# A change to a kernel

A Trainium2 kernel in Tile. Each change is traced through the code before it is run; then its result is given, and at the end why.

## The inputs

From the reference program:

~~~python
D_MODEL = 1024
BATCH = 1
SEQ = 256
DEPTH = 2
CHUNK = 64
Q_BLOCK = 128
HEAD_DIM = 64
ATTN_HEADS = D_MODEL // 128
CONV_GROUPS = D_MODEL // 256
HGRN_HEADS = D_MODEL // 256
CONV_WIDTH = 3
ATTN_W = ATTN_HEADS * HEAD_DIM
CONV_C = CONV_GROUPS * HEAD_DIM
HGRN_W = HGRN_HEADS * HEAD_DIM
D_MIX = ATTN_W + CONV_C + HGRN_W
IN_SIZES = (ATTN_W, ATTN_W, ATTN_W, ATTN_HEADS,
            CONV_C, CONV_C, CONV_C,
            HGRN_W, HGRN_W, HGRN_W, HGRN_W)
D_IN = sum(IN_SIZES)
IN_SPLITS = [int(v) for v in np.cumsum(IN_SIZES)[:-1]]
D_FF = (7 * D_MODEL) // 2
N_EXPERTS = 8
TOP_K = 2
N_DENSE = (DEPTH + 1) // 2
N_MOE = DEPTH // 2
EPS = 1e-6
FORGET_BIAS_MEAN = 3.0
MASK_VALUE = -1e30
MASK_LOG_DECAY = -1e4
TINY = 1e-30
kernel_name = "hybrid_fox_shortconv_hgrn2_moe"
_drawn_inputs = setup_inputs
def setup_inputs(seed: int = 0) -> dict:
    key = jax.random.key(seed)
    ks = jax.random.split(key, 24)
    f32 = jnp.float32
    nrm = lambda k, shape, s: jax.random.normal(k, shape, f32) * s
    return {
        "x": nrm(ks[0], (BATCH, SEQ, D_MODEL), 1.0),
        "norm_mix": 1.0 + nrm(ks[1], (DEPTH, D_MODEL), 0.02),
        "w_in": nrm(ks[2], (DEPTH, D_MODEL, D_IN), D_MODEL ** -0.5),
        "attn_f_bias": FORGET_BIAS_MEAN + nrm(ks[3], (DEPTH, ATTN_HEADS), 0.1),
        "q_norm_gain": 1.0 + nrm(ks[4], (DEPTH, HEAD_DIM), 0.02),
        "k_norm_gain": 1.0 + nrm(ks[5], (DEPTH, HEAD_DIM), 0.02),
        "conv_w": nrm(ks[6], (DEPTH, CONV_WIDTH, CONV_C), CONV_WIDTH ** -0.5),
        "hgrn_lb_logits": nrm(ks[7], (DEPTH, HGRN_W), 0.1),
        "mix_out_gain": 1.0 + nrm(ks[8], (DEPTH, D_MIX), 0.02),
        "w_out": nrm(ks[9], (DEPTH, D_MIX, D_MODEL), D_MIX ** -0.5),
        "norm_ffn": 1.0 + nrm(ks[10], (DEPTH, D_MODEL), 0.02),
        "ffn_w_gate": nrm(ks[11], (N_DENSE, D_MODEL, D_FF), D_MODEL ** -0.5),
        "ffn_w_up": nrm(ks[12], (N_DENSE, D_MODEL, D_FF), D_MODEL ** -0.5),
        "ffn_w_down": nrm(ks[13], (N_DENSE, D_FF, D_MODEL), D_FF ** -0.5),
        "moe_router_w": nrm(ks[14], (N_MOE, D_MODEL, N_EXPERTS), D_MODEL ** -0.5),
        "moe_router_b": nrm(ks[15], (N_MOE, N_EXPERTS), 0.01),
        "moe_w_gate": nrm(ks[16], (N_MOE, N_EXPERTS, D_MODEL, D_FF), D_MODEL ** -0.5),
        "moe_w_up": nrm(ks[17], (N_MOE, N_EXPERTS, D_MODEL, D_FF), D_MODEL ** -0.5),
        "moe_w_down": nrm(ks[18], (N_MOE, N_EXPERTS, D_FF, D_MODEL), D_FF ** -0.5),
    }
def setup_inputs(seed=0):
    import zlib
    import numpy as np
    out = dict(_drawn_inputs(seed))
    spreads = {}
    factors = {'hgrn_lb_logits': 7.13, 'moe_router_b': 14.768, 'k_norm_gain': 2.909}
    for name, (base, spread) in spreads.items():
        noise = np.random.default_rng([zlib.crc32(name.encode()), seed]).standard_normal(out[name].shape)
        drawn = base * np.exp(spread * noise) if base else spread * noise
        out[name] = __import__('jax').numpy.asarray(drawn.astype(out[name].dtype))
    for name, factor in factors.items():
        out[name] = (out[name] * factor).astype(out[name].dtype)
    return out
~~~

## The kernel

This version passes the check below. Parts that the changes do not touch are left out, as marked.

~~~python
from contextlib import ExitStack
import concourse.bass as bass
import concourse.tile as tile
from concourse import mybir
F32 = mybir.dt.float32
F32R = mybir.dt.float32r
BF16 = mybir.dt.bfloat16
I32 = mybir.dt.int32
U32 = mybir.dt.uint32
AF = mybir.ActivationFunctionType
ALU = mybir.AluOpType
AX = mybir.AxisListType
PSUM = bass.MemoryType.PSUM
P = 128
D = 1024
T = 256
KT = D // P
# ... lines 18 to 34 left out
SM_FB = 76
SM_WF = 78
SM_WR = 206
SM_N = 270
class Stream:
    def __init__(self, nc, raw, parts):
# ... lines 41 to 43 left out
        self.src, self.raw, self.hi, self.lo = [], {}, {}, {}
# ... lines 45 to 49 left out
    def more(self, raw, until=None):
# ... lines 51 to 69 left out
    def part(self, n, parts, name):
# ... lines 71 to 73 left out
        if not h:
            parts[i] = self.parts.tile([P, 2048], F32R, name=name, bufs=dict(whi=HI_BUFS, wlo=LO_BUFS)[name])
# ... lines 76 to 78 left out
        s = slice(0, a) if wide else slice(h * a // 2, (h + 1) * a // 2)
        return v[:, s], parts[i][:, s]
    def high(self):
# ... lines 82 to 84 left out
        if hi is not None:
            self.nc.scalar.activation(hi, x, AF.Copy)
    def low(self):
# ... lines 88 to 90 left out
        x, lo = self.part(self.n_lo, self.lo, "wlo")
        self.n_lo += 1
        if lo is not None:
            a = lo.shape[1]
            self.nc.vector.tensor_tensor(lo, x, self.hi[i][:, h * a:(h + 1) * a].bitcast(F32), ALU.subtract)
# ... lines 96 to 99 left out
    def get(self, c, h):
# ... lines 101 to 108 left out
        return self.hi[i][:, q * n:(q + 1) * n], self.lo[i][:, q * n:(q + 1) * n]
class Kern:
    def __init__(self, tc, ctx, d):
        self.tc, self.nc, self.d = tc, tc.nc, d
        self.const = ctx.enter_context(tc.tile_pool(name="const", bufs=1))
        self.res = ctx.enter_context(tc.tile_pool(name="res", bufs=1))
        self.raw = ctx.enter_context(tc.tile_pool(name="rawp", bufs=RAW_BUFS))
        parts = ctx.enter_context(tc.tile_pool(name="parts", bufs=1))
        self.blocks = ctx.enter_context(tc.tile_pool(name="blocks", bufs=1))
        self.tags = self.TAGS
        self.banks_pool = tc.tile_pool(name="banks", bufs=1, space=PSUM)
        self.banks = self.banks_pool.__enter__()
        self.st = Stream(self.nc, self.raw, parts)
        self.bg = []
    stage = "all"
    TAGS = dict(z=3, lv=2, S=3)
    MOE_TAGS = dict(z=2, lv=2, ls=2, S=2)
    def block(self, i, dt=F32):
        return self.blocks.tile([P, 2048], dt, name=f"b{i}")
    def bank(self, tag="S"):
        return self.banks.tile([P, 512], F32, name=tag, bufs=self.tags[tag])
    def bank2(self, tag="S"):
        return self.bank(tag).rearrange("p (j t) -> p j t", j=2)
    def tick(self, n=1):
        for _ in range(n):
            if self.bg:
                self.bg.pop(0)()
    def load_x(self):
        nc = self.nc
        self.xT = self.res.tile([P, KT, T], F32, name="xT")
        xv = self.d["xt"].rearrange("(k p) t -> p k t", p=P)
        self.sm = self.const.tile([P, SM_N], F32, name="sm")
        nc.sync.dma_start(self.sm, self.d["small"])
# ... lines 142 to 151 stand in the diff
        nc.vector.memset(self.ones, 1.0 / D)
        self.ones1 = c.tile([P, 1], F32, name="ones1")
        nc.vector.memset(self.ones1, 1.0 / D)
        self.eps = c.tile([P, 1], F32, name="eps")
        nc.vector.memset(self.eps, EPS)
        nc.gpsimd.iota(jp, pattern=[[1, P]], base=0, channel_multiplier=-1)
        self.ident = c.tile([P, P], F32, name="ident")
        nc.vector.tensor_scalar(self.ident, jp, 0.0, None, ALU.is_equal)
        def later():
            self.identb = m.tile([P, P], BF16, name="identb")
            nc.vector.tensor_scalar(self.identb, jp, 0.0, None, ALU.is_equal)
            self.causal = m.tile([P, P], BF16, name="causal")
            nc.vector.tensor_scalar(self.causal, jp, 0.0, -1e30, ALU.is_gt, ALU.mult)
            self.before = c.tile([P, P], BF16, name="before")
            nc.vector.tensor_scalar(self.before, jp, 0.0, None, ALU.is_gt)
            self.onesb = c.tile([P, P], BF16, name="onesb")
            nc.gpsimd.memset(self.onesb, 1.0)
            nc.gpsimd.iota(it, pattern=[[-2, KT], [1, 16]], base=0, channel_multiplier=0)
            self.E = m.tile([P, KT, 16], F32, name="E")
            nc.vector.tensor_scalar(self.E[0:64], it[0:64], 0.0, 1.0 / 64, ALU.is_equal, ALU.mult)
            nc.vector.tensor_scalar(self.E[64:P], it[64:P], 1.0, 1.0 / 64, ALU.is_equal, ALU.mult)
            nc.gpsimd.iota(itb, pattern=[[2, KT], [1, 2], [0, 64]], base=0, channel_multiplier=-1)
            self.B = m.tile([48, KT, P], F32R, name="B")
            nc.gpsimd.memset(self.B.bitcast(F32), 0.0)
            for o in (0, 32):
                nc.vector.tensor_scalar(self.B[o:o + 16].rearrange("p k c -> p (k c)"),
                                        itb.rearrange("p k a b -> p (k a b)"), 0.0, None, ALU.is_equal)
            self.rr = []
            for i in range(2):
                t = m.tile([48, T], F32R, name=f"rr{i}")
                nc.gpsimd.memset(t.bitcast(F32), 0.0)
# ... lines 183 to 203 stand in the diff
            self.lmask = {}
            nc.gpsimd.memset(onesf, 1.0)
            for w in (1, 2, 4, 8, 16, 32, 64):
                n = 64 // w
                mk = m.tile([P, 64], F32, name=f"lm{w}")
                nc.gpsimd.affine_select(mk, onesf, pattern=[[-2 * w, n], [0, w]], compare_op=ALU.is_ge,
                                        fill=0.0, base=0, channel_multiplier=1)
                nc.gpsimd.affine_select(mk, mk, pattern=[[2 * w, n], [0, w]], compare_op=ALU.is_gt,
                                        fill=0.0, base=w, channel_multiplier=-1)
                self.lmask[w] = mk
            lg = self.sm[:, SM_LB:SM_LB + 4].rearrange("p (l c) -> p l c", l=2)
# ... lines 215 to 217 left out
            for l in range(2):
                nc.vector.tensor_tensor(ex[:, l], lg[:, l], mx, ALU.subtract)
            nc.scalar.activation(ex, ex, AF.Exp)
            sm = lbt[:, 2:4]
            nc.vector.tensor_tensor(sm, ex[:, 0], ex[:, 1], ALU.add)
            nc.vector.reciprocal(sm, sm)
            pr = lbt[:, 8:12].rearrange("p (l c) -> p l c", l=2)
            for l in range(2):
                nc.vector.tensor_tensor(pr[:, l], ex[:, l], sm, ALU.mult)
            self.lb = m.tile([P, 2, 2], F32, name="lb")
            self.omlb = m.tile([P, 2, 2], F32, name="omlb")
            nc.vector.tensor_tensor(self.lb[:, 0], pr[:, 0], pr[:, 0], ALU.subtract)
            nc.vector.tensor_tensor(self.lb[:, 1], pr[:, 0], pr[:, 1], ALU.add)
            nc.vector.tensor_tensor(self.lb[:, 1], self.lb[:, 1], pr[:, 0], ALU.subtract)
            nc.vector.tensor_scalar(self.omlb, self.lb, -1.0, 1.0, ALU.mult, ALU.add)
        return later
    def rstd(self, a, y, t):
        nc = self.nc
        nc.scalar.activation(t, a, AF.Ln, bias=self.eps[:a.shape[0]])
        nc.scalar.activation(y, t, AF.Exp, scale=-0.5)
# ... lines 238 to 240 left out
    def split_x(self, col, k, hk):
        nc = self.nc
        hi = hk.tile([P, T], F32R, name="hi")
        lo = hk.tile([P, T], F32R, name="lo")
        g = self.sm[:, col + k:col + k + 1]
        nc.scalar.activation(hi, self.xT[:, k], AF.Copy, scale=g)
        nc.vector.scalar_tensor_tensor(lo, self.xT[:, k], g, hi.bitcast(F32), ALU.mult, ALU.subtract)
        return hi, lo
# ... lines 249 to 252 left out
    def token_scale(self, tmp, out):
# ... lines 254 to 262 left out
        ms = self.bank("lv")
        nc.tensor.matmul(ms[:, :T], self.ones, s[:, 0], start=True, stop=True)
        R = out.tile([P, T], F32, name="R", bufs=1)
        self.rstd(ms[:, :T], R, out.tile([P, T], F32, name="rs_t", bufs=1))
        pt = self.bank("lv")
        for t in range(2):
            nc.tensor.transpose(pt[:, t * P:(t + 1) * P], R[:, t * P:(t + 1) * P], self.ident)
        rt = out.tile([P, 2], F32, name="rt", bufs=1)
        nc.vector.tensor_copy(rt, pt[:, :T].rearrange("p (t q) -> p t q", t=2)[:, :, 0])
        return R, rt
    def chunk(self, c, h, banks, ticks=1):
        def part(p, bank):
            wh, wl = self.st.get(c, p)
            for n, (o, cols, *tok) in enumerate(bank):
                for i in range(2):
                    hi, lo = h[2 * p + i]
                    f, e = p + i + n == 0, p == 3 and i == 1
                    if tok:
                        ts, = tok
                        ops = ((hi[:, ts], wh[:, i, cols]), (hi[:, ts], wl[:, i, cols]), (lo[:, ts], wh[:, i, cols]))
                    else:
                        ops = ((wh[:, i, cols], hi), (wh[:, i, cols], lo), (wl[:, i, cols], hi))
                    for m, (a, b) in enumerate(ops):
                        self.mm(o, a, b, f and m == 0, e and m == 2)
        for p in (0, 1):
            for bank in banks:
                part(p, bank)
            self.tick(ticks)
        for bank in banks:
            for p in (2, 3):
                part(p, bank)
            self.tick(ticks)
    def chunk_t(self, c, h, tiles=4, ticks=1):
        z = [self.bank2("z") for _ in range(tiles // 2)]
        self.chunk(c, h, [[(z[b][:, j], slice((2 * b + j) * P, (2 * b + j + 1) * P)) for j in range(2)]
                          for b in range(tiles // 2)], ticks)
        return z
    def mm(self, out, lhsT, rhs, start, stop):
        self.nc.tensor.matmul(out, lhsT, rhs, start=start, stop=stop, skip_group_check=True)
    def head_scale(self, a, pool, by=None):
# ... lines 303 to 305 left out
        r = pool.tile([P, T], F32, name="rs_y", bufs=1)[:16]
        self.rstd(a, r, pool.tile([P, T], F32, name="rs_t", bufs=1)[:16])
        if by is not None:
            nc.vector.tensor_tensor(r, r, by, ALU.mult)
        nc.scalar.activation(rr[0:16], r, AF.Copy)
        nc.vector.tensor_tensor(rr[32:48], r, rr[0:16].bitcast(F32), ALU.subtract)
# ... lines 312 to 322 left out
    def mixer(self, l, plan, h, hk, next_col):
        nc, tc = self.nc, self.tc
        with ExitStack() as ctx:
            ta = ctx.enter_context(tc.tile_pool(name="mx_ta", bufs=3))
            tl = ctx.enter_context(tc.tile_pool(name="mx_tl", bufs=2))
            to = ctx.enter_context(tc.tile_pool(name="mx_to", bufs=2))
            sml = ctx.enter_context(tc.tile_pool(name="mx_sml", bufs=4))
            return self.mixer_body(l, plan, h, hk, next_col, ta, tl, to, sml)
    def mixer_body(self, l, plan, h, hk, next_col, ta, tl, to, sml):
        nc = self.nc
        tmp = lambda: ta.tile([P, 2, T], F32, name="t2")
        wide = lambda a: a[:, None, :].to_broadcast([P, 2, T])
        flat = lambda a: a.rearrange("p c t -> p (c t)")
        even_odd = (slice(0, 64), slice(64, P))
# ... lines 337 to 348 stand in the diff
        wp, wq = b0[:, 0], b0[:, 1]
        R = rt = R2 = None
        def scales():
            nonlocal R, rt, R2
            R, rt = self.token_scale(tmp, sml)
            R2 = sml.tile([P, T], F32, name="R2", bufs=1)
            nc.vector.tensor_tensor(R2, R, R, ALU.mult)
        self.bg = [scales, forget_weights] + late
        z = self.chunk_t(plan["rqf"], h)
        rq, rk, rg, rv = (part(b1, i, 2) for i in (0, 2, 4, 6))
        nc.vector.tensor_tensor(rq, z[0], wide(R), ALU.mult)
        sf = tl.tile([P, 2, T], F32, name="ee")
        nc.vector.tensor_tensor(sf, z[1], wide(R), ALU.mult)
        zi, zg = self.bank2("z"), self.bank2("z")
        self.chunk(plan["rig"], h, [[(zg[:, j], slice(T + j * P, T + (j + 1) * P)) for j in range(2)],
                                    [(zi[:, t], slice(0, T), toks[t]) for t in range(2)]])
        nc.vector.tensor_tensor(rg, zg, wide(R), ALU.mult)
        sq, sg = tmp(), tmp()
        nc.scalar.activation(rk, sf, AF.Sigmoid, scale=-1.0)
        nc.scalar.activation(sf, sf, AF.Sigmoid)
        nc.scalar.activation(sq, rq, AF.Sigmoid)
        nc.scalar.activation(sg, rg, AF.Sigmoid)
        table = self.log_exp()
        for t in range(2):
            nc.scalar.activation(rv[:, t], zi[:, t], AF.Copy, scale=rt[:, t:t + 1])
        nc.vector.tensor_tensor(rq, rq, sq, ALU.mult)
        nc.vector.tensor_tensor(rg, rg, sg, ALU.mult)
        pf = self.bank()[:, :T]
        for k in range(KT):
# ... lines 378 to 400 stand in the diff
                lb, om = self.lb[:, l, c:c + 1], self.omlb[:, l, c:c + 1]
                nc.vector.tensor_scalar(sf[:, c], sf[:, c], om, lb, ALU.mult, ALU.add)
                nc.vector.tensor_scalar(rk[:, c], rk[:, c], om, None, ALU.mult)
            la = tl.tile([P, 2, T], F32, name="ee")
            nc.vector.tensor_scalar(la, sf, 1e-30, 2.0 ** 50, ALU.max, ALU.mult)
            nc.vector.tensor_scalar(la, la, 1.0, None, ALU.min)
            nc.vector.tensor_scalar(sf, sf, 2.0 ** -50, None, ALU.max)
            with self.tc.issue_after(table.ins):
                nc.scalar.activation(sf, sf, AF.Ln)
# ... lines 410 to 413 left out
        A = b2[:, 0:4 * T].rearrange("p (u g s) -> p u g s", u=2, g=4)
        X = b2[:, 6 * T:8 * T].rearrange("p (u c t) -> p u c t", u=2, c=2)
        def diagonal():
            pd = [self.bank("lv") for _ in range(2)]
            for g in range(4):
                ts, c = toks[g // 2], g % 2
                for u, r in enumerate(even_odd):
                    self.mm(pd[u][:, g * P:(g + 1) * P], rk[r, c, ts], rq[r, c, ts], True, True)
            for u in range(2):
                nc.vector.tensor_tensor(A[:, u], pd[u].rearrange("p (g s) -> p g s", g=4),
                                        self.ident[:, None, :].to_broadcast([P, 4, P]), ALU.mult)
        mv = [to.tile([P, 2, 2, 2, 64], F32, name="on") for _ in range(2)]
        for t in mv:
            nc.gpsimd.memset(t, 0.0)
        def level(m):
# ... lines 429 to 432 left out
            nc.vector.tensor_tensor(zv[:, :, 0], ref, cv[:, :, 0], ALU.subtract)
            if m < P:
                nc.vector.tensor_tensor(zv[:, :, 1], cv[:, :, 1], ref, ALU.subtract)
                nc.scalar.activation(zz, zz, AF.Exp)
            else:
                nc.scalar.activation(zv[:, :, 0], zv[:, :, 0], AF.Exp)
                nc.scalar.activation(zv[:, :, 1], cv[:, :, 1], AF.Exp)
            nc.vector.tensor_tensor(zv[:, :, 0], zv[:, :, 0], kv[:, :, 0], ALU.mult)
            if m == P:
                nc.vector.tensor_tensor(zv[:, :, 1], zv[:, :, 1], qv[:, :, 1], ALU.mult)
                pl = [self.bank("lv")[:, :T] for _ in range(2)]
                for c in range(2):
                    for u, r in enumerate(even_odd):
                        self.mm(pl[u][:, c * P:(c + 1) * P], zz[r, c, 0:P], zz[r, c, P:T], True, True)
                for u in range(2):
                    nc.scalar.activation(X[:, u], pl[u].rearrange("p (c t) -> p c t", c=2), AF.Copy)
                return
            mv.reverse()
            for u, r in enumerate(even_odd):
                out = mv[0][:, u].rearrange("p c t (n m) -> p (c t n) m", m=m)
                nc.vector.tensor_tensor(out[r], zv[r, :, 1], qv[r, :, 1], ALU.mult)
            pl = self.bank("lv").rearrange("p (g u s) -> p g u s", g=4, u=2)
            for g in range(4):
                self.mm(pl[:, g], zz[:, g % 2, toks[g // 2]], mv[0][:, :, g % 2, g // 2], True, True)
# ... lines 457 to 471 left out
        def hgrn_out():
            po = self.bank2("lv")
            for n in range(4):
                u, c = n % 2, n // 2
                r, vs = even_odd[u], slice(n * 64, n * 64 + 64)
                self.mm(po[r, c, 0:P], rv[:, 0, vs], A[:, u, c], True, True)
                self.mm(po[r, c, P:T], rv[:, 0, vs], X[:, u, c], True, False)
                self.mm(po[r, c, P:T], rv[:, 1, vs], A[:, u, 2 + c], False, True)
            nc.scalar.activation(yr, po, AF.Copy)
        def out_norm(k, y):
            s = to.tile([P, 2, T], F32, name="on")
            nc.scalar.activation(s, y, AF.Square)
            ms = self.bank("lv")[:16, :T]
            for j in range(2):
                self.mm(ms, self.E[:, k + j], s[:, j], j == 0, j == 1)
            rr = self.head_scale(ms, sml)
            pb = self.bank2("lv")
            for j in range(2):
                self.mm(pb[:, j], self.B[:, k + j], rr, True, True)
            if k == 6:
                nc.vector.tensor_tensor(y, y, rg, ALU.mult)
            yn = to.tile([P, 2, T], F32, name="on")
            for j in range(2):
                g = self.sm[:, SM_GOUT + 8 * l + k + j:SM_GOUT + 8 * l + k + j + 1]
                nc.vector.scalar_tensor_tensor(yn[:, j], y[:, j], g, pb[:, j], ALU.mult, ALU.mult)
                hi = hk.tile([P, T], F32R, name="hi")
                lo = hk.tile([P, T], F32R, name="lo")
                nc.scalar.activation(hi, yn[:, j], AF.Copy)
                nc.vector.tensor_tensor(lo, yn[:, j], hi.bitcast(F32), ALU.subtract)
                yh[k + j] = (hi, lo)
        self.bg = [decays, diagonal] + [lambda m=m: level(m) for m in (1, 2, 4, 8, 16, 32, 64, 128)]
        av = part(b3, 4, 4).rearrange("p (t a) c -> p t (a c)", t=2)
        zv = [self.bank("z"), self.bank("z")]
        self.chunk(plan["v"], h, [[(zv[t], slice(0, 512), toks[t])] for t in range(2)])
        for t in range(2):
            nc.scalar.activation(av[:, t], zv[t], AF.Copy, scale=rt[:, t:t + 1])
        b0 = self.block(0)
        qn, kn = part(b0, 0, 4), part(b0, 4, 4)
        ms = self.bank()[:16, :T]
        for i, w in enumerate((qn, kn)):
            z = self.chunk_t(plan["qk"[i]], h)
            g = self.sm[:, SM_GK + l:SM_GK + l + 1] if i else self.gq8[:, l:l + 1]
            for b in range(2):
                s = tmp()
                nc.scalar.activation(s, z[b], AF.Square)
                nc.scalar.activation(w[:, 2 * b:2 * b + 2], z[b], AF.Copy, scale=g)
                for j in range(2):
                    n = 4 * i + 2 * b + j
                    self.mm(ms, self.E[:, n], s[:, j], n == 0, n == 7)
        a = sml.tile([16, T], F32, name="rs_a", bufs=1)
        nc.vector.tensor_tensor(a, ms, R2[:16], ALU.mult)
        forget()
        rr = self.head_scale(a, sml, R[:16])
        for j in range(0, 8, 2):
            pb = self.bank2()
            for i in range(2):
                self.mm(pb[:, i], self.B[:, j + i], rr, True, True)
# ... lines 529 to 581 stand in the diff
        cx, cb = tmp(), tmp()
        nc.vector.tensor_tensor(cx, z[0], wide(R2), ALU.mult)
        nc.vector.tensor_tensor(cb, z[1], wide(R), ALU.mult)
        zc, = self.chunk_t(plan["cc"], h, 2, 2)
        u = ta.tile([P, 2, T + 2], F32, name="u", tag="t2")
        nc.vector.memset(u[:, :, 0:2], 0.0)
        nc.vector.tensor_tensor(u[:, :, 2:], zc, cx, ALU.mult)
        yc = cum
        cw = lambda j, c: self.sm[:, SM_CONV + 6 * l + 2 * j + c:SM_CONV + 6 * l + 2 * j + c + 1]
        for c in range(2):
# ... lines 592 to 595 left out
        self.tick(len(self.bg))
        out_norm(4, yc)
        over(2)
        out_norm(2, ya[:, 2:4])
        over(3)
        z = [self.bank2(t) for t in ("z", "z", "z", "S")]
# ... lines 602 to 606 left out
    def project(self, z, c, x, first, last):
        def part(r, b):
            wh, wl = self.st.get(c, r)
            hi, lo = x[r]
            for j in (2 * b, 2 * b + 1):
                o, s = z[b][:, j % 2], slice(j * P, (j + 1) * P)
                self.mm(o, wh[:, 0, s], hi, first and r == 0 and j % 2 == 0, False)
                self.mm(o, wh[:, 0, s], lo, False, False)
                self.mm(o, wl[:, 0, s], hi, False, last and r == 3)
# ... lines 616 to 619 left out
    def residual_bank(self, z, b):
        k = slice(2 * b, 2 * b + 2)
# ... lines 622 to 630 left out
    def plan_swiglu(self, wg, wu, wd):
# ... lines 632 to 634 left out
        for b in range(NB + 1):
            if b < NB:
                c = slice(b * 512, (b + 1) * 512)
# ... lines 638 to 643 left out
    def ffn(self, plan, h, hk, next_col):
        nc, tc = self.nc, self.tc
        g, u, dn = plan
        with ExitStack() as ctx:
            sml = ctx.enter_context(tc.tile_pool(name="ff_sml", bufs=1))
            tp = ctx.enter_context(tc.tile_pool(name="ff_tmp", bufs=4))
            R = None
            def up(b):
                nonlocal R
                zg = self.chunk_t(g[b], h)
                if b == 0:
                    s = self.block(0).rearrange("p (n c t) -> p n c t", n=4, c=2)
                    s = [s[:, n] for n in range(4)]
                    R, _ = self.token_scale(lambda: s.pop(0), sml)
                Rb = R[:, None, :].to_broadcast([P, 2, T])
# ... lines 659 to 667 left out
                for i in range(2):
# ... lines 669 to 672 left out
                    nc.scalar.activation(ah, a, AF.Copy)
                    nc.vector.tensor_tensor(al, a, ah.bitcast(F32), ALU.subtract)
# ... lines 675 to 677 left out
            def down(b, a):
                if b == 0:
                    y.extend(self.bank2(t) for t in ("S", "S", "S", "lv"))
# ... lines 681 to 687 left out
    def plan_moe(self, j):
        d = self.d
        more = [(r, b) for r in range(NBIG) for b in range(NB)]
        less = [(r, b) for r in range(NBIG, NE) for b in range(NB)]
        blocks, more = more[:LEAD], more[LEAD:]
        for i, x in enumerate(less):
# ... lines 694 to 696 left out
        steps = [(k, i - j) for i in range(n + 2) for j, k in enumerate("gud") if 0 <= i - j < n]
# ... lines 698 to 708 left out
        for kind, i in steps:
            r, b = blocks[i]
            if kind != "d":
                w = d["moe_w_gate" if kind == "g" else "moe_w_up"]
                halves = (half(w, r, q, 4, slice(b * 512, (b + 1) * 512)) for q in (0, 4))
            else:
                halves = (half(d["moe_w_down"], r, 4 * b + q, 2, slice(0, D)) for q in (0, 2))
# ... lines 716 to 718 left out
    def moe(self, l, plan, z):
        nc, tc = self.nc, self.tc
        blocks, steps, plan = plan
        with ExitStack() as ctx:
            big = ctx.enter_context(tc.tile_pool(name="me_big", bufs=1))
            xps = [ctx.enter_context(tc.tile_pool(name=f"me_x{i}", bufs=1)) for i in range(5)]
            yp = ctx.enter_context(tc.tile_pool(name="me_y", bufs=1))
            xbuf = lambda i: xps[i].tile([P, 2, KT, P], F32R, name=f"x{i}")
# ... lines 727 to 737 left out
            order = big.tile([P, NE], I32, name="order")
            over = big.tile([P, 1], I32, name="over")
            iot = big.tile([P, P], F32, name="iot")
            nc.gpsimd.iota(iot, pattern=[[1, P]], base=1, channel_multiplier=0,
                           allow_small_or_imprecise_dtypes=True)
            iot2 = iot[:, None, 0:64].to_broadcast([P, 2, 64])
            both = big.tile([P, 64], F32, name="both")
            nc.vector.tensor_tensor(both, self.ident[:, 0:64], self.ident[:, 64:P], ALU.add)
            S = big.tile([P, 2, 2, P], F32R, name="S")
            S2 = big.tile([P, 2, NE - 1 - NBIG, P], F32R, name="S2")
            def select(where, i, r):
                for t in range(2):
                    nc.vector.tensor_scalar(S[:, t, i], iot, where[:, t, r:r + 1], None, ALU.is_equal)
            def select2(r):
                for t in range(2):
                    out = S2[:, t, r - NBIG] if r < NE - 1 else S[:, t, 1]
                    nc.vector.tensor_scalar(out.rearrange("p (a b) -> p a b", a=2), iot2, rslot[:, t, r:r + 1], None,
                                            ALU.is_equal)
            sTs, xs, acts, ys = {}, {}, {}, {}
            def rows(k, n, rhs):
                pg = self.bank()
                for j in range(2):
                    for t in range(2):
                        self.mm(pg[:, j * T:(j + 1) * T], (hth, htl)[n][:, t, (k + j) * P:(k + j + 1) * P], rhs(t),
                                t == 0, t == 1)
                return pg
            def back(Sm, i, r):
                pt = self.bank()
                for t in range(2):
                    nc.tensor.transpose(pt[:, t * P:(t + 1) * P], Sm[:, t, i].bitcast(F32), self.ident)
                for t in range(2):
                    self.mm(pt[:, 2 * P:2 * P + 2], Sm[:, t, i].bitcast(F32), rgates[:, t, r], t == 0, t == 1)
                sT = tp.tile([P, T], F32R, name="sT", bufs=4)
                gs = tp.tile([P, 2], F32, name="gs", bufs=4)
                nc.scalar.activation(sT, pt[:, 0:2 * P], AF.Copy)
                nc.vector.tensor_copy(gs, pt[:, 2 * P:2 * P + 2])
                sTs[r] = (sT, gs)
            def gather(ranks):
                for r, x in ranks:
                    xs[r] = xbuf(x) if r < NBIG else xbuf(x)[:, 0]
                def step(k, n):
                    pv = rows(k, n, lambda t: S[:, t].rearrange("p a b -> p (a b)"))
                    pv = pv.rearrange("p (j a b) -> p j a b", j=2, a=2)
                    for i, (r, _) in enumerate(ranks):
                        if r >= NBIG:
                            nc.scalar.activation(xs[r][:, k:k + 2, n * 64:(n + 1) * 64], pv[:, :, i, 0:64], AF.Copy)
                            continue
                        dst = xs[r][:, n, k:k + 2]
                        if r > 0 or n == 0:
                            nc.scalar.activation(dst, pv[:, :, i], AF.Copy)
                        else:
                            nc.vector.tensor_copy(dst, pv[:, :, i])
                return [lambda k=k, n=n: step(k, n) for k in range(0, KT, 2) for n in range(2)]
            def gather2():
# ... lines 792 to 794 left out
                def step(k, n):
                    pv = rows(k, n, lambda t: S2[:, t, :, 0:64])
                    pv = pv.rearrange("p (j a b) -> p a j b", j=2, a=4)
                    for m in range(2):
                        nc.scalar.activation(pair[m][:, :, k:k + 2, n * 64:(n + 1) * 64], pv[:, 2 * m:2 * m + 2],
                                             AF.Copy)
                return [lambda k=k, n=n: step(k, n) for k in range(0, KT, 2) for n in range(2)]
            order_of = {getattr(mybir.EngineType, n) for n in ("PE", "Activation", "DVE")}
            ctx.enter_context(tc.manual_schedule(engines=order_of))
            with tc.tile_pool(name="me_route", bufs=1) as rp:
# ... lines 805 to 820 left out
            self.banks = ctx.enter_context(tc.tile_pool(name="mbanks", bufs=1, space=PSUM))
# ... lines 822 to 844 left out
            def turn(r, a, extra=None):
                pt = self.bank()
                if r < NBIG:
                    for q in range(4):
                        nc.tensor.transpose(pt[:, q * P:(q + 1) * P], a[0][:, q * P:(q + 1) * P], self.ident)
                    ah, al = (tp.tile([P, 4, P], F32R, name=n) for n in ("ah", "al"))
                    pv = pt.rearrange("p (r s) -> p r s", r=4)
                    nc.scalar.activation(ah, pv, AF.Copy)
                    nc.vector.tensor_tensor(al, pv, ah.bitcast(F32), ALU.subtract)
                    return ah, al
                pv = pt.rearrange("p (m r s) -> p m r s", m=2, r=4)
                for m in range(2):
                    for q in range(4):
                        self.mm(pv[:, m, q], a[m][:, q * P:(q + 1) * P], both, True, True)
                ac = tp.tile([P, 4, 64], F32, name="al")
                nc.scalar.activation(ac, pv[:, 0], AF.Silu)
                nc.vector.tensor_tensor(ac, ac, pv[:, 1], ALU.mult)
                x = tp.tile([P, 4, P], F32R, name="ah") if extra is None else xbuf(extra)[:, 0, 0:4]
                nc.scalar.activation(x[:, :, 0:64], ac, AF.Copy)
                nc.vector.tensor_tensor(x[:, :, 64:P], ac, x[:, :, 0:64].bitcast(F32), ALU.subtract)
                return x,
# ... lines 866 to 958 left out
            self.overflow(xbuf(4), xbuf(0), tp, ybuf, S, slot, room, gates, rgates, over, hth, htl, iot)
    def route(self, l, z, rp, ybuf, hth, htl, gates, rgates, slot, rslot, room, order, over, iot):
        nc = self.nc
        h = rp.tile([P, KT, T], F32, name="h32")
        plT = rp.tile([NE, T], F32, name="plT")
        wr = self.sm[:, SM_WR:SM_WR + 64].rearrange("p (k e) -> p k e", e=NE)
        toks = (slice(0, P), slice(P, T))
        pl, ms = self.bank("lv")[:NE, :T], self.bank("lv")[:, 0:2]
        def logits(b):
            for k in (2 * b, 2 * b + 1):
                self.mm(pl, wr[:, k], h[:, k], k == 0, k == KT - 1)
        hp = {}
        def turn(t, g):
            hp[t, g] = self.bank("z" if (t, g) != (1, 1) else "S")
            for k in range(4):
                nc.tensor.transpose(hp[t, g][:, k * P:(k + 1) * P], h[:, 4 * g + k, toks[t]], self.ident)
        sq = ybuf().bitcast(F32).rearrange("p a b (j t) -> p (a b) j t", j=2)
        sq = [sq[:, b] for b in range(4)]
        def scaled(k):
            g = self.sm[:, SM_GFFN + 8 * l + k:SM_GFFN + 8 * l + k + 1]
            if k % 2:
                nc.scalar.activation(h[:, k], self.xT[:, k], AF.Copy, scale=g)
# ... lines 981 to 1000 left out
        for t in range(2):
            self.mm(ms[:, t:t + 1], sq[0][:, 0, toks[t]], self.ones1, t == 0, True)
        nc.scalar.activation(plT, pl, AF.Copy)
        pl = self.bank("lv")[:, 0:2 * NE].rearrange("p (t e) -> p t e", t=2)
        for t in range(2):
            nc.tensor.transpose(pl[:, t], plT[:, toks[t]], self.ident[:NE, :NE])
        for t, g in ((0, 0), (1, 0), (0, 1)):
            turn(t, g)
        rt = rp.tile([P, 2], F32, name="rt")
        self.rstd(ms, rt, rp.tile([P, 2], F32, name="rtt"))
        def high(t, g):
            s = slice(g * 512, (g + 1) * 512)
            nc.scalar.activation(hth[:, t, s], hp[t, g], AF.Copy)
        for t, g in ((0, 0), (1, 0), (0, 1)):
            high(t, g)
        def low(t, g):
            s = slice(g * 512, (g + 1) * 512)
            nc.vector.tensor_tensor(htl[:, t, s], hp[t, g], hth[:, t, s].bitcast(F32), ALU.subtract)
# ... lines 1019 to 1021 left out
        for t in range(2):
            nc.vector.scalar_tensor_tensor(lg[:, t], pl[:, t], rt[:, t:t + 1], self.sm[:, SM_RB:SM_RB + NE],
# ... lines 1024 to 1029 left out
        nc.vector.tensor_tensor(w[:, :, 1], top[:, :, 1], top[:, :, 0], ALU.subtract)
        nc.scalar.activation(w[:, :, 1], w[:, :, 1], AF.Exp)
# ... lines 1032 to 1034 left out
        for i in range(2):
            nc.vector.tensor_tensor(e01[i], iot[:, None, 0:NE].to_broadcast([P, 2, NE]),
                                    xf[:, :, i:i + 1].to_broadcast([P, 2, NE]), ALU.is_equal)
# ... lines 1038 to 1041 left out
        pp = self.bank("lv")
        self.mm(pp[:, 0:8], self.before, selb[:, 0], True, True)
        self.mm(pp[:, 8:16], self.onesb, selb[:, 0], True, False)
        self.mm(pp[:, 8:16], self.before, selb[:, 1], False, True)
        for t in range(2):
            self.mm(pp[:, 16:24], self.onesb, selb[:, t], t == 0, t == 1)
        counts = rp.tile([P, NE], F32, name="counts")
        nc.scalar.activation(counts, pp[:, 16:24], AF.Copy)
        turn(1, 1)
# ... lines 1051 to 1054 left out
        def rest():
            ids = iot[:, 0:NE]
            key = rp.tile([P, NE], F32, name="key")
            nc.vector.scalar_tensor_tensor(key, counts, 8.0, ids, ALU.mult, ALU.subtract)
# ... lines 1059 to 1063 left out
            nc.vector.tensor_reduce(rank, sq8, AX.X, ALU.add)
            perm = rp.tile([P, NE, NE], F32, name="perm")
            nc.vector.tensor_tensor(perm, ids[:, :, None].to_broadcast([P, NE, NE]),
                                    rank[:, None, :].to_broadcast([P, NE, NE]), ALU.is_equal)
            nc.vector.tensor_tensor(sq8, perm, ids[:, None, :].to_broadcast([P, NE, NE]), ALU.mult)
            nc.vector.tensor_reduce(key, sq8, AX.X, ALU.add)
            nc.vector.tensor_scalar(order, key, -1.0, None, ALU.add)
            by = rp.tile([P, 2, NE, NE], F32, name="by")
            def by_rank(out, a):
                nc.vector.tensor_tensor(by, perm[:, None].to_broadcast([P, 2, NE, NE]),
                                        a[:, :, None, :].to_broadcast([P, 2, NE, NE]), ALU.mult)
                nc.vector.tensor_reduce(out, by, AX.X, ALU.add)
# ... lines 1076 to 1086 left out
            nc.vector.tensor_tensor(key, room, counts, ALU.subtract)
            mn = rp.tile([P, 1], F32, name="mn")
            nc.vector.tensor_reduce(mn, key, AX.X, ALU.min)
            nc.vector.tensor_scalar(over, mn, -1.0, 0.0, ALU.mult, ALU.max)
        return low, rest
    def overflow(self, xb, wb, tp, ybuf, S, slot, room, gates, rgates, over, hth, htl, iot):
        nc, d = self.nc, self.d
        n = nc.values_load(over[0:1, 0:1], min_val=0, max_val=T)
        with self.tc.If(n > 0):
            xb, wb, yb = (t.bitcast(F32).rearrange("p a k c -> p (a k c)") for t in (xb, wb, ybuf()))
            a = xb[:, 1536:2048]
            x = xb[:, 0:D].rearrange("p (k c) -> p k c", k=KT)
# ... lines 1099 to 1107 left out
            hi32, lo32, Sr = hth.bitcast(F32), htl.bitcast(F32), S[:, 0]
            S = Sr.bitcast(F32)
            nc.vector.tensor_tensor(slot, slot, room[:, None, :].to_broadcast([P, 2, NE]), ALU.subtract)
            gt = tp.tile([P, 2, 2], F32, name="gt")
            nc.vector.tensor_copy(gt[:, :, 1], rgates[:, :, 0, 1])
            for e in range(NE):
                nc.vector.tensor_copy(gt[:, :, 0], gates[:, :, e])
                for t in range(2):
                    nc.vector.tensor_scalar(Sr[:, t], iot, slot[:, t, e:e + 1], None, ALU.is_equal)
                for k in range(KT):
                    pg = self.bank()[:, :P]
                    for i in range(4):
                        self.mm(pg, (hi32, lo32)[i % 2][:, i // 2, k * P:(k + 1) * P], S[:, i // 2], i == 0, i == 3)
                    nc.vector.tensor_copy(x[:, k], pg)
                pt = self.bank()
                for t in range(2):
                    nc.tensor.transpose(pt[:, t * P:(t + 1) * P], S[:, t], self.ident)
                for t in range(2):
                    self.mm(pt[:, T:T + 2], S[:, t], gt[:, t], t == 0, t == 1)
                sT, gs = xb[:, D:D + T], xb[:, D + T:D + T + 2]
                nc.vector.tensor_copy(sT, pt[:, 0:T])
                nc.vector.tensor_copy(gs, pt[:, T:T + 2])
                y = [self.bank("lv"), self.bank("lv")]
                for b in range(NB):
                    c = slice(b * 512, (b + 1) * 512)
                    zz = []
                    for nm in ("gate", "up"):
                        w = d["moe_w_" + nm][0, e].rearrange("(k p) c -> p k c", p=P)[:, :, c]
                        zz.append(self.bank("z"))
                        for q in range(0, KT, 4):
                            for k, v in weights(w[:, q:q + 4], 4):
                                self.mm(zz[-1], x[:, q + k], v, q + k == 0, q + k == KT - 1)
                    nc.scalar.activation(a, zz[0], AF.Silu, scale=gs[:, 1:2])
                    nc.vector.scalar_tensor_tensor(a, zz[1], gs[:, 1:2], a, ALU.mult, ALU.mult)
                    pa = self.bank()
                    for r in range(4):
                        nc.tensor.transpose(pa[:, r * P:(r + 1) * P], a[:, r * P:(r + 1) * P], self.ident)
# ... lines 1145 to 1147 left out
                    for q in range(0, 4, 2):
                        for r, v in weights(w[:, q:q + 2], 2):
                            for i in range(2):
                                self.mm(y[i], aT[:, q + r], v[:, i * 512:(i + 1) * 512], b + q + r == 0,
# ... lines 1152 to 1154 left out
                for k in range(KT):
                    pg = self.bank()[:, :T]
                    self.mm(pg, yb[:, k * P:(k + 1) * P], sT, True, True)
                    nc.vector.tensor_tensor(self.xT[:, k], self.xT[:, k], pg, ALU.add)
            for k in range(0, KT, 4):
# ... lines 1160 to 1163 left out
    def run(self):
# ... lines 1165 to 1170 left out
        with self.tc.tile_pool(name="mconst", bufs=1) as self.mconst, self.tc.tile_pool(name="hk", bufs=10) as hk:
            h = [self.split_x(SM_GMIX, k, hk) for k in range(KT)]
# ... lines 1173 to 1182 left out
        else:
            for k in range(0, KT, 4):
# ... lines 1185 to 1187 left out
        Kern(tc, ctx, d).run()
_WEIGHTS = ["w_in", "w_out", "ffn_w_gate", "ffn_w_up", "ffn_w_down",
            "moe_w_gate", "moe_w_up", "moe_w_down"]
def layout(inputs):
    import numpy as np
    g = {n: np.asarray(a) for n, a in inputs.items()}
    arrays = {n: np.ascontiguousarray(g[n]) for n in _WEIGHTS}
    arrays["xt"] = np.ascontiguousarray(g["x"][0].T)
    def cols(a):
        return a.reshape(-1, a.shape[-1] // P, P).transpose(2, 0, 1).reshape(P, -1)
# ... lines 1198 to 1204 stand in the diff
        np.tile(g["q_norm_gain"].T, (2, 1)), np.tile(g["k_norm_gain"].T, (2, 1)),
        cols(g["conv_w"]), cols(g["hgrn_lb_logits"]),
        np.broadcast_to(g["moe_router_b"][0], (P, NE)), fb,
        rows(g["w_in"][:, :, 1536:1544]), rows(g["moe_router_w"])], axis=1))
    return arrays
def kernel(**inputs):
    import numpy as np
    import concourse.bacc as bacc
    from concourse.bass_utils import run_bass_kernel_spmd
    arrays = layout(inputs)
# ... lines 1215 to 1222 left out
~~~

## The check

Each version is built for the chip and then run in the instruction-level simulator with its race detector on. The run must end, and the outputs must be finite and agree with the reference within bounds. A version can fail by a data race, a semaphore race, a deadlock, NaN or inf, wrong values, a read of memory that it has not written, or a refusal by the build. The simulator fills memory that was never written with NaN and refuses most reads of bytes that still belong to an earlier tile. Tile gives a tile its slot at its first write; tiles of one tag take their slots in the order in which the code first writes them, while other ready work may be reordered; a deadlock over slots is found when the kernel is built. The race detector takes semaphore waits and drains, with what follows from them, as order. Queue order serves between TensorE's matmuls and transposes, except in the row-tile case below; on another engine it does not order a compute instruction's write after an earlier compute instruction's read, whatever the distance. It also counts as data races, when nothing orders them, two engines on one PSUM bank and 32-partition quadrant, reads included; two matmuls from different row tiles of one tiling mode into one bank and quadrant; and two Pool instructions in which different Q7 cores both read or both write the same 16 partitions, the cores being counted from each operand's start partition. A wait on an engine's compute instruction covers its earlier compute instructions. Most reads of SBUF or PSUM bytes last written under another tensor's name are refused, padding included.

## Change 1, to the kernel above

~~~diff
--- before.py
+++ after.py
@@ -142,10 +142,11 @@
         parts = [lambda a=a, b=b: nc.sync.dma_start(self.xT[:, a:b], xv[:, a:b]) for a, b in ((0, 2), (2, 4), (4, 8))]
         parts.pop(0)()
         self.st.between = parts
-    def constants(self, scr, itb):
+    def constants(self, scr, itb, ith):
         nc, c, m = self.nc, self.const, self.mconst
         scr, itb = scr.bitcast(I32), itb.bitcast(I32).rearrange("p (k a b) -> p k a b", k=KT, a=2)
-        jp, it, ith = scr[:, 0:P], scr[:, P:2 * P].rearrange("p (k c) -> p k c", k=KT), scr[:104, 256:264]
+        ith = ith.bitcast(I32).rearrange("p (n q) -> p n q", n=8)
+        jp, it = scr[:, 0:P], scr[:, P:2 * P].rearrange("p (k c) -> p k c", k=KT)
         onesf = scr.bitcast(F32)[:, 264:328]
         lbt = scr.bitcast(F32)[:, 328:344]
         self.ones = m.tile([P, P], F32, name="ones")
@@ -183,21 +184,13 @@
                 self.rr.append(t)
             self.gq8 = m.tile([P, 2], F32, name="gq8")
             nc.vector.tensor_scalar(self.gq8, self.sm[:, SM_GQ:SM_GQ + 2], 0.125, None, ALU.mult)
-            nc.gpsimd.iota(ith, pattern=[[1, 8]], base=0, channel_multiplier=-1)
-            self.h1 = m.tile([104, 8], F32, name="h1")
-            self.h2 = m.tile([104, 8], F32, name="h2")
-            self.ra = m.tile([104, 1], F32, name="ra")
-            self.rb = m.tile([104, 1], F32, name="rb")
-            for t in (self.h1, self.h2, self.ra, self.rb):
-                nc.vector.memset(t, 0.0)
-            for o in (0, 32, 64, 96):
-                nc.vector.tensor_scalar((self.h2 if o < 64 else self.h1)[o:o + 8], ith[o:o + 8], float(-o), None,
-                                        ALU.is_equal)
-            nc.vector.memset(self.ra[0:8], -1.0)
-            for o in (64, 96):
-                nc.vector.memset(self.rb[o:o + 8], 1.0)
-            self.ones104 = m.tile([104, T], F32, name="ones104")
-            nc.gpsimd.memset(self.ones104, 1.0)
+            nc.gpsimd.iota(ith, pattern=[[1, 8], [0, P]], base=0, channel_multiplier=-1)
+            self.head = m.tile([40, 8, P], F32R, name="head")
+            for p, o in ((slice(0, 32), 0), (slice(32, 40), 32)):
+                nc.vector.tensor_scalar(self.head[p].rearrange("p n q -> p (n q)"),
+                                        ith[p].rearrange("p n q -> p (n q)"), float(-o), None, ALU.is_equal)
+            self.ones40 = m.tile([40, T], F32, name="ones40")
+            nc.gpsimd.memset(self.ones40, 1.0)
             self.reset = m.tile([P, 2, P], F32, name="reset")
             nc.gpsimd.memset(self.reset, 1.0)
             nc.gpsimd.memset(self.reset[:, :, 0:1], 0.0)
@@ -337,12 +330,12 @@
         toks = (slice(0, P), slice(P, T))
         part = lambda b, i, n: b[:, i * T:(i + n) * T].rearrange("p (c t) -> p c t", c=n)
         b1, b2, b3 = (self.block(i) for i in (1, 2, 3))
-        late = [self.constants(b2[:, 6 * T:8 * T], b3[0:16, 0:4 * T])] if l == 0 else []
+        late = [self.constants(b2[:, 6 * T:8 * T], b3[0:16, 0:4 * T], b3[0:40, 4 * T:8 * T])] if l == 0 else []
         def forget_weights():
             wf = self.sm[:, SM_WF + 64 * l:SM_WF + 64 * (l + 1)].rearrange("p (k h) -> p k h", h=8)
             nc.gpsimd.memset(wp.bitcast(F32), 0.0)
             nc.gpsimd.memset(wq.bitcast(F32), 0.0)
-            for o in (0, 32, 64, 96):
+            for o in (0, 32):
                 nc.scalar.activation(wp[:, :, o:o + 8], wf, AF.Copy)
                 nc.vector.tensor_tensor(wq[:, :, o:o + 8], wf, wp[:, :, o:o + 8].bitcast(F32), ALU.subtract)
         b0 = self.block(0, F32R).rearrange("p (n k c) -> p n k c", n=2, k=KT)
@@ -378,23 +371,22 @@
             self.mm(pf, wp[:, k], h[k][0], k == 0, False)
             self.mm(pf, wp[:, k], h[k][1], False, False)
             self.mm(pf, wq[:, k], h[k][0], False, k == KT - 1)
-        dd = sml.tile([104, T], F32R, name="dd", bufs=1)
-        rhs = sml.tile([104, T], F32R, name="frhs", bufs=1)
-        fx = ta.tile([104, T], F32, name="fx", tag="t2")
-        fa = ta.tile([104, T], F32, name="fa", tag="t2")
-        fb = self.sm[:104, SM_FB + l:SM_FB + l + 1]
-        nc.vector.tensor_tensor(fx, pf[:104], R[:104], ALU.mult)
+        rhs = sml.tile([40, 3 * P], F32R, name="frhs", bufs=1)
+        fx = ta.tile([40, T], F32, name="fx", tag="t2")
+        fa = ta.tile([40, T], F32, name="fa", tag="t2")
+        fb = self.sm[:40, SM_FB + l:SM_FB + l + 1]
+        nc.vector.tensor_tensor(fx, pf[:40], R[:40], ALU.mult)
         def forget():
             nc.scalar.activation(fa, fx, AF.Abs, bias=fb)
             nc.scalar.activation(fa, fa, AF.Exp, scale=-1.0)
             nc.scalar.activation(fa, fa, AF.Ln, bias=1.0)
             nc.vector.tensor_scalar(fx, fx, fb, 0.0, ALU.add, ALU.min)
             nc.vector.tensor_tensor(fx, fx, fa, ALU.subtract)
-            nc.vector.tensor_tensor_scan(fa, self.ones104, fx, 0.0, ALU.mult, ALU.add)
-            nc.scalar.activation(dd, fa, AF.Copy)
-            nc.vector.tensor_scalar(rhs, dd.bitcast(F32), self.ra, self.rb, ALU.mult, ALU.add)
-            nc.vector.tensor_tensor(rhs[32:40], dd[32:40].bitcast(F32), fa[32:40], ALU.subtract)
-            nc.vector.tensor_tensor(dd[96:104], fa[96:104], dd[96:104].bitcast(F32), ALU.subtract)
+            nc.vector.tensor_tensor_scan(fa, self.ones40, fx, 0.0, ALU.mult, ALU.add)
+            nc.scalar.activation(rhs[:, 0:T], fa, AF.Copy, scale=-1.0)
+            lo = rhs[32:40, 0:T]
+            nc.vector.scalar_tensor_tensor(lo, fa[32:40], -1.0, lo.bitcast(F32), ALU.mult, ALU.subtract)
+            nc.scalar.activation(rhs[:, T:3 * P], rhs[:, 0:P].bitcast(F32), AF.Copy)
         cum = part(b2, 4, 2)
         def decays():
             for c in range(2):
@@ -529,53 +521,60 @@
             w = (qn, kn)[j // 4][:, j % 4:j % 4 + 2]
             nc.vector.tensor_tensor(w, w, pb, ALU.mult)
         ya = part(b3, 0, 4)
-        S = {}
-        def scores(n):
-            if n > 7:
+        S, pms, pTs = {}, {}, {}
+        def scores(p):
+            if p > 3:
                 return
-            r, c = even_odd[n % 2], n // 2
-            lh = sml.tile([104, T], F32R, name="lh", bufs=2)
-            nc.vector.tensor_scalar(lh, dd.bitcast(F32), self.h1[:, n:n + 1], self.h2[:, n:n + 1], ALU.mult, ALU.add)
-            b = self.bank()
-            S[n] = (b[:, T:T + P], b[:, 0:T])
+            b = [self.bank(), self.bank()]
+            S[p] = [(x[:, T:T + P], x[:, 0:T]) for x in b]
+            for u in range(2):
+                self.mm(b[u][:, 0:3 * P], self.head[:, 2 * p + u], rhs, True, False)
             for t in (1, 0):
-                w = (t + 1) * P
-                self.mm(b[:, (1 - t) * T:(2 - t) * T], lh[:, toks[t]], rhs, True, False)
-                self.mm(S[n][t], qn[r, c, toks[t]], kn[r, c, 0:w], False, False)
-                self.mm(S[n][t][:, w - P:w], self.identb, self.causal, False, True)
-        def attend(n):
-            r, c, vs = even_odd[n % 2], n // 2, slice(n * 64, n * 64 + 64)
-            Pm = sml.tile([P, 3, P], F32, name="Pm", bufs=2)
-            pm = (Pm[:, 2], Pm[:, 0:2].rearrange("p a b -> p (a b)"))
-            nm = sml.tile([P, 2], F32, name="nm")
-            sm = sml.tile([P, 2], F32, name="ssum")
+                for u, r in enumerate(even_odd):
+                    self.mm(S[p][u][t], qn[r, p, toks[t]], kn[r, p, 0:(t + 1) * P], False, False)
             for t in (1, 0):
-                nc.vector.tensor_reduce(nm[:, t:t + 1], S[n][t], AX.X, ALU.max, negate=True)
-                nc.scalar.activation(pm[t], S[n][t], AF.Exp, bias=nm[:, t:t + 1], accum_out=sm[:, t:t + 1])
+                for u in range(2):
+                    self.mm(S[p][u][t][:, t * P:(t + 1) * P], self.identb, self.causal, False, True)
+        def soft(p):
+            Pm = sml.tile([P, 2, 3, P], F32, name="Pm", bufs=2)
+            nm = sml.tile([P, 2, 2], F32, name="nm")
+            sm = sml.tile([P, 2, 2], F32, name="ssum")
+            pms[p] = Pm
+            pm = [(Pm[:, u, 2], Pm[:, u, 0:2].rearrange("p a b -> p (a b)")) for u in range(2)]
+            for u in range(2):
+                for t in (1, 0):
+                    nc.vector.tensor_reduce(nm[:, u, t:t + 1], S[p][u][t], AX.X, ALU.max, negate=True)
+                    nc.scalar.activation(pm[u][t], S[p][u][t], AF.Exp, bias=nm[:, u, t:t + 1],
+                                         accum_out=sm[:, u, t:t + 1])
             nc.vector.reciprocal(sm, sm)
-            for t in (1, 0):
-                nc.vector.tensor_scalar(pm[t], pm[t], sm[:, t:t + 1], None, ALU.mult)
-            pt = self.bank()
-            for i, b in enumerate((2, 0, 1)):
-                nc.tensor.transpose(pt[:, i * P:(i + 1) * P], Pm[:, b], self.ident)
-            pT = sml.tile([P, 3 * P], F32, name="pT", bufs=2)
-            nc.scalar.activation(pT, pt[:, 0:3 * P], AF.Copy)
-            o = self.bank()[r, :T]
-            self.mm(o, av[:, 0, vs], pT[:, 0:T], True, False)
-            self.mm(o[:, P:T], av[:, 1, vs], pT[:, T:3 * P], False, True)
-            nc.scalar.activation(ya[r, c], o, AF.Copy)
+            for u in range(2):
+                for t in (1, 0):
+                    nc.vector.tensor_scalar(pm[u][t], pm[u][t], sm[:, u, t:t + 1], None, ALU.mult)
+        def turn(p):
+            pTs[p] = sml.tile([P, 2, 3 * P], F32, name="pT", bufs=2)
+            for u in range(2):
+                pt = self.bank("lv" if u else "S")
+                for i, b in enumerate((2, 0, 1)):
+                    nc.tensor.transpose(pt[:, i * P:(i + 1) * P], pms[p][:, u, b], self.ident)
+                nc.scalar.activation(pTs[p][:, u], pt[:, 0:3 * P], AF.Copy)
+        def attend(p):
+            o = self.bank("lv")[:, :T]
+            for k in range(2):
+                for u, r in enumerate(even_odd):
+                    vs = slice((2 * p + u) * 64, (2 * p + u + 1) * 64)
+                    self.mm(o[r, k * P:T], av[:, k, vs], pTs[p][:, u, k * T:k * P + T], k == 0, k == 1)
+            nc.scalar.activation(ya[:, p], o, AF.Copy)
         scores(0)
-        scores(1)
         def over(i):
             if next_col is None:
                 self.st.more(lambda: self.block(i))
-        for n in range(8):
-            self.bg += [lambda n=n: attend(n), lambda n=n: scores(n + 2)]
-            if n == 1:
+        for p in range(4):
+            self.bg += [lambda p=p, f=f: f(p) for f in (soft, lambda p: scores(p + 1), turn, attend)]
+            if p == 0:
                 self.bg.append(hgrn_out)
-            if n == 3:
+            if p == 1:
                 self.bg += [lambda: out_norm(6, yr), lambda: out_norm(0, ya[:, 0:2]), lambda: over(1)]
-            if n == 5:
+            if p == 2:
                 self.bg.append(lambda: over(0))
         self.tick(2)
         z = self.chunk_t(plan["cxb"], h, 4, 3)
@@ -1198,7 +1197,7 @@
     def rows(a):
         return a.reshape(-1, KT, P, 8).transpose(2, 0, 1, 3).reshape(P, -1)
     fb = np.zeros((P, 2), g["attn_f_bias"].dtype)
-    for o in (0, 32, 64, 96):
+    for o in (0, 32):
         fb[o:o + 8] = g["attn_f_bias"].T
     arrays["small"] = np.ascontiguousarray(np.concatenate([
         cols(g["norm_mix"]), cols(g["norm_ffn"]), cols(g["mix_out_gain"]),
~~~

### Trace

1. Hunks in order.
- `constants`: new argument `ith`, an I32 view [40, 8, 128] of `b3`.
- `later`: `h1`, `h2`, `ra`, `rb`, `ones104` go; `head` [40, 8, 128] F32R and `ones40` come.
- Call site: `b3[0:40, 4 * T:8 * T]` is passed as `ith`.
- `forget_weights`: copies at columns 0 and 32 only.
- `forget`: `dd` goes; `rhs` becomes [40, 384], `fx` and `fa` 40 rows.
- Attention: head pairs, with `scores`, `soft`, `turn`, `attend`; PSUM tags "S" (3 slots) and "lv" (2 slots); `Pm`, `pT` doubled; new `bg` order.
- `layout`: `fb` rows at 0 and 32 only.

2. `ith` and `head`. The iota writes n − p into `b3` columns 1024..2047, partitions 0..39, with p the partition. `itb` holds columns 0..1023, so the two are disjoint. On partitions 0..31, `is_equal` with 0 gives `head[p, n] = 1` for p = n. On 32..39, n − p = −32 gives p = n + 32. All 40 rows are written. Both VectorE operands start at partition 0 or 32. Does `av = part(b3, 4, 4)` overwrite `ith` early? It is the same tile `b3`, and its ScalarE write is traced after the reads, so Tile makes it wait.

3. `rhs`. `pf` columns of `wp`, `wq` outside 0..7 and 32..39 come from the memsets, so `pf[:40]` is zero on rows 8..31, and `fb` is zero there. Then `fa` = ln 2, and the scan stays finite, near −177 at the end; `head` multiplies those rows by 0. `rhs[:, 0:T]` = rounded −cum. Rows 32..39 become `(fa * -1) - lo`, the remainder; both SBUF inputs start at partition 32. Columns 256..383 copy columns 0..127 after that. All 384 columns are written before `scores(0)`, since `forget()` is called earlier.

4. Values. The first matmul gives each query row −cum[key]: columns 0..255 for `S[p][u][1]`, columns 256..383 for `S[p][u][0]`, keys 0..127. The query's own cum term is dropped. It is constant along a row, and `nm` subtracts the row maximum, so the softmax is unchanged. The causal matmul lands on `[:, t * P:(t + 1) * P]`, as `w - P:w` did. Start is set once per bank over columns 0..383, and every later write falls inside them and accumulates.

5. Row tiles in `scores`. `qn[r, p, ...]` with r = 0:64 goes to `b[0]`, r = 64:128 to `b[1]`: different banks. The `head` matmul has 40 rows from partition 0, and its output fills all 128 partitions of `b[u]`. For u = 0 it shares rows 0..63 with the `qn` matmul. For u = 1 the bank receives the `head` matmul from row position 0, then, one instruction later (after `S[p][0][1]`), the `qn[64:128]` matmul from row position 64.

6. Is that one tiling mode? The old `lh` had 104 rows, more than 64, so it took the full array and was no 64-row tile. A 40-row operand exceeds 32 and fits 64, which is the size of the `qn` operand; both outputs are 128 columns wide. The Trainium skill, "TensorE: Matmul & The Clock Gate", states that the row position follows the operands' start partition and that matmuls in distinct row groups run concurrently. So `self.mm(b[1][:, 0:3 * P], self.head[:, 2 * p + 1], rhs, True, False)` is row tile 0 and `self.mm(S[p][1][1], qn[64:128, ...], ...)` is row tile 64, both into bank `b[1]`, all four quadrants. How 40 rows are rounded is not stated outright; the skill lists only 64×64 and 32×32 tiles, and 40 cannot sit in a 32-row strip. The dtypes differ, F32R against F32, which does not move the tile position.

7. Does any wait order the two? Queue order does not serve across row tiles of one tiling mode in one bank and quadrant. The `qn` matmul waits on VectorE's `tensor_tensor(w, w, pb, ALU.mult)`, which follows `pb` matmuls traced before `scores(0)`. That wait covers those earlier matmuls, not the `head` matmul. The in-between matmul goes to `b[0]` and adds no wait. No printed line waits on the completion of the `head` matmul. The Trainium skill, "PSUM — Partial Sum Buffer", says different row tiles must not reach one bank at the same time and that software has to synchronise them. This is a PSUM conflict in `scores(0)` of layer 0, and again for every p.

8. Slots of "S". `scores(0)` takes two. Order per p: `soft(p)`, `scores(p + 1)`, `turn(p)`, `attend(p)`. `soft(0)` ends the reads of both banks; `scores(1)` takes two; `turn(0)` u = 0 takes the third and frees it at its copy. `soft(1)` frees two, `scores(2)` takes them. At p = 3 `scores(4)` returns at once. Peak is three. At the start, the last `pb` is freed by its VectorE read, and `ms` by `a`.

9. Slots of "lv". `turn` u = 1, `attend`, `hgrn_out` and `out_norm` each finish their reads within the call; `out_norm` holds `ms` then `pb`, two at most. The `level` calls also close their banks. No cycle appears in the printed lines.

10. `attend`. k = 0: `o[r, 0:256]` from `pT[:, u, 0:256]` (blocks 2 and 0, keys 0..127). k = 1: `o[r, 128:256]` from `pT[:, u, 256:384]`. Each u starts its own two quadrants, so the second start leaves the first group's bits alone. Operands have 128 rows: column tiles, not row tiles. `ya[:, p]` is read by `out_norm(0, ya[:, 0:2])` after p = 1, in order. One ScalarE copy reads the bank after all four matmuls.

11. `Pm`, `pT`, `nm`, `ssum`. Every slice is written before it is read; `reciprocal(sm, sm)` follows all four accumulator writes. With bufs 2, `Pm` of p is released by `turn(p)` before `soft(p + 2)`.

12. Space per partition. Added: `head` 4096 B, `Pm` 3072 B, `pT` 3072 B, `rhs` 512 B, total 10752 B. Removed: `dd` 1024 B, `lh` 2048 B, the four small tiles under 128 B. Net growth is about 7.5 KiB. `RAW_BUFS`, `HI_BUFS` and `LO_BUFS` are left out, so the total cannot be formed.

13. Weighing. Values, slots and written bytes close. The fault that stands is steps 5 to 7: two 64-row tiles write bank `b[1]` with only queue order between them, on every schedule. It rests on the 40-row matmul counting as a 64-row tile. A refusal for space would come earlier but is not shown by the printed lines. The forecast is a data race in `scores(0)`.

Verdict before the run: it fails with a data race (chance of passing: 30 in 100).

### Result

The version failed with a data race.

~~~text
PsumBankConflict: PSUM bank conflict (core 0): PE WRITE(S_1041) and the earlier PE WRITE(S_1041) both use PSUM bank 7, partitions 0-31, and nothing orders them: the earlier instruction is PE instruction #572 and engine PE is only synchronized with PE instructions through #557. PSUM collision: two Tensor Engine matmuls from different row tiles (stationary operands at SBUF partitions 0 and 64, tiling mode 64x128) write the same PSUM bank quadrant (partitions 0-127 and 0-127) without ordering. The PE array runs different row tiles of one tiling mode concurrently; on trn2 this is NRT error 1004 (PSUM_COLLISION) at 4 or more fp32 columns per matmul and silently wrong sums at 1-2 columns.
Prior Instruction I-1043 :  PE Matmult wait:S[DVE_49]>=153 out=[dt.float32@S_1041_set:[[512, 128], [1, 384]]] in=[dt.float32r@frhs_540_set:[[384, 40], [1, 384]], dt.float32r@head_318_set+128:[[1024, 40], [1, 128]]] start_tensor_calc=True stop_tensor_calc=False tile_size=(64, 128) tile_position=(0, 0) 
Current Instruction I-1045 :  PE Matmult out=[dt.float32@S_1041_set:[[512, 128], [1, 256]]] in=[dt.float32@b0_669_set+132096:[[2048, 64], [1, 256]], dt.float32@b0_669_set+131200:[[2048, 64], [1, 128]]] start_tensor_calc=False stop_tensor_calc=False tile_size=(64, 128) tile_position=(64, 0) 
~~~

## Trying a fix

Steps 5 to 7 found this. I-1043 is the 40-row `head` matmul, tile position (0, 0); I-1045 is `qn[64:128]`, position (64, 0), same bank `S_1041`, both `tile_size=(64, 128)`. A repair must take the `head` matmul out of that mode: zero-weighted rows up to 104 do.

~~~diff
--- before.py
+++ after.py
@@ -186,10 +186,10 @@
             nc.vector.tensor_scalar(self.gq8, self.sm[:, SM_GQ:SM_GQ + 2], 0.125, None, ALU.mult)
             nc.gpsimd.iota(ith, pattern=[[1, 8], [0, P]], base=0, channel_multiplier=-1)
-            self.head = m.tile([40, 8, P], F32R, name="head")
-            for p, o in ((slice(0, 32), 0), (slice(32, 40), 32)):
+            self.head = m.tile([104, 8, P], F32R, name="head")
+            for p, o in ((slice(0, 104), 0), (slice(32, 40), 32)):
                 nc.vector.tensor_scalar(self.head[p].rearrange("p n q -> p (n q)"),
                                         ith[p].rearrange("p n q -> p (n q)"), float(-o), None, ALU.is_equal)
-            self.ones40 = m.tile([40, T], F32, name="ones40")
-            nc.gpsimd.memset(self.ones40, 1.0)
+            self.ones104 = m.tile([104, T], F32, name="ones104")
+            nc.gpsimd.memset(self.ones104, 1.0)
             self.reset = m.tile([P, 2, P], F32, name="reset")
             nc.gpsimd.memset(self.reset, 1.0)
@@ -331,5 +331,5 @@
         part = lambda b, i, n: b[:, i * T:(i + n) * T].rearrange("p (c t) -> p c t", c=n)
         b1, b2, b3 = (self.block(i) for i in (1, 2, 3))
-        late = [self.constants(b2[:, 6 * T:8 * T], b3[0:16, 0:4 * T], b3[0:40, 4 * T:8 * T])] if l == 0 else []
+        late = [self.constants(b2[:, 6 * T:8 * T], b3[0:16, 0:4 * T], b3[0:104, 4 * T:8 * T])] if l == 0 else []
         def forget_weights():
             wf = self.sm[:, SM_WF + 64 * l:SM_WF + 64 * (l + 1)].rearrange("p (k h) -> p k h", h=8)
@@ -372,9 +372,9 @@
             self.mm(pf, wp[:, k], h[k][1], False, False)
             self.mm(pf, wq[:, k], h[k][0], False, k == KT - 1)
-        rhs = sml.tile([40, 3 * P], F32R, name="frhs", bufs=1)
-        fx = ta.tile([40, T], F32, name="fx", tag="t2")
-        fa = ta.tile([40, T], F32, name="fa", tag="t2")
-        fb = self.sm[:40, SM_FB + l:SM_FB + l + 1]
-        nc.vector.tensor_tensor(fx, pf[:40], R[:40], ALU.mult)
+        rhs = sml.tile([104, 3 * P], F32R, name="frhs", bufs=1)
+        fx = ta.tile([104, T], F32, name="fx", tag="t2")
+        fa = ta.tile([104, T], F32, name="fa", tag="t2")
+        fb = self.sm[:104, SM_FB + l:SM_FB + l + 1]
+        nc.vector.tensor_tensor(fx, pf[:104], R[:104], ALU.mult)
         def forget():
             nc.scalar.activation(fa, fx, AF.Abs, bias=fb)
@@ -383,5 +383,5 @@
             nc.vector.tensor_scalar(fx, fx, fb, 0.0, ALU.add, ALU.min)
             nc.vector.tensor_tensor(fx, fx, fa, ALU.subtract)
-            nc.vector.tensor_tensor_scan(fa, self.ones40, fx, 0.0, ALU.mult, ALU.add)
+            nc.vector.tensor_tensor_scan(fa, self.ones104, fx, 0.0, ALU.mult, ALU.add)
             nc.scalar.activation(rhs[:, 0:T], fa, AF.Copy, scale=-1.0)
             lo = rhs[32:40, 0:T]
~~~

With 104 rows the `head` matmul exceeds a 64-row tile, as `lh` did, so no 64-row tile at position 0 writes `b[1]`. Rows 40 to 103 of `head` are written as zeros, and those of `rhs` are finite, since `pf` and `fb` are zero there. The second `is_equal` only replaces rows 32 to 39. Bytes per partition do not grow. What remains is a later fault in the new attention order that this stop hid. Chance of passing: 87 in 100.

The patched version passed the check.

The run confirms that 104 rows clear the conflict, and that the values, slots and space hold in the simulator; the patched version was not run on a chip. It is a cure: the pair of row tiles is gone and no wait is added. The try's "must" is too strict: a wait between the two matmuls would also order them; that was not tried. It keeps the paired heads and gives up only the 40-row height. The widened tiles were tested together, and the run does not show which smaller row count would do.

## Why change 1 failed

The rule that decides the case is printed in the message: different row tiles of one tiling mode run concurrently, so queue order does not order their writes. The Trainium skill, "PSUM — Partial Sum Buffer", agrees, and by its measurements a chip would be harmed at these widths too (not run). Before the change, `lh` had 104 rows, too many for a 64-row tile.

The trace in hindsight. Steps 5 to 7 decided it and named the reported pair.

Step 5, "one instruction later": it is the second matmul after, I-1045 against I-1043.

Step 6, "lists only 64×64 and 32×32 tiles": the page cited in that step also describes row-only and column-only packing, and the message prints 64x128.

Step 7, "The `qn` matmul waits on VectorE's": I-1045 carries no wait; the printed VectorE wait is on I-1043.

Step 6 inferred that 40 rows round to 64, and the printed tile size settles it. Step 12 left the space total open; the build found space. The repeat "for every p" in step 7 was not reached by the failing run.

To carry over. When a change alters a matmul's contraction rows or their start partition, work out its row tile again; 40 rows made a 64-row tile here. List the other matmuls that write its PSUM bank and quadrants, and check that none of the same tiling mode sits in a different row tile with only queue order between them.
